# Layer with state-space, attention, product-key expert, gated convolution and MLP blocks

A Trainium2 kernel in Tile, and a series of changes to it. Each change is traced through the code, then its result is given.

The kernel runs one layer over 256 tokens and 2048 features, with features on the 128 partitions. `load_half` brings each weight half through the sync queue into `raw`; ScalarE copies the high part to `wh`, VectorE subtracts for the low part `wl`, and `mm3` accumulates three float32r matmuls in an `mm` bank of PSUM. Between these GEMM tiles `pump` runs small pieces from `todo`, paid for from `purse`, with their VectorE instructions placed behind the last split by `tc.issue_after`. In the expert part, `select` and `slots` choose experts, `gate_tokens` turns the choice into gates stored in the DRAM tile `gdr`, `up_tile` fills one `act` tile per group of eight blocks of 128 experts, and `weigh` and `down` consume the groups in order. Pool tags with fixed slot counts and the tracked dependencies of each tile order the engines.

## The inputs

The reference program's inputs, by name, type and shape:

~~~text
x: float32 [1, 256, 2048]
c: float32 [1, 2048]
w_ada: float32 [1, 2048, 12288]
b_ada: float32 [1, 12288]
norm1_g: float32 [1, 2048]
norm2_g: float32 [1, 2048]
w_in: float32 [1, 2048, 3608]
w_out: float32 [1, 2048, 2048]
beta_ssm: float32 [1, 1024]
beta_attn: float32 [1, 1024]
ssm_lam_re: float32 [1, 64, 64]
ssm_lam_im: float32 [1, 64, 64]
ssm_log_dt: float32 [1, 64]
ssm_b_re: float32 [1, 64, 64, 16]
ssm_b_im: float32 [1, 64, 64, 16]
ssm_c_re: float32 [1, 64, 16, 64]
ssm_c_im: float32 [1, 64, 16, 64]
ssm_d: float32 [1, 64, 16]
ssm_w_glu: float32 [1, 1024, 1024]
ssm_b_glu: float32 [1, 1024]
cmp_pe_k: float32 [1, 32, 128]
cmp_w1_k: float32 [1, 4096, 256]
cmp_w2_k: float32 [1, 256, 128]
cmp_pe_v: float32 [1, 32, 128]
cmp_w1_v: float32 [1, 4096, 256]
cmp_w2_v: float32 [1, 256, 128]
rel_bias: float32 [32, 8]
peer_w_q: float32 [1, 2048, 2048]
peer_k1: float32 [1, 128, 128]
peer_k2: float32 [1, 128, 128]
peer_u: float32 [1, 16384, 2048]
peer_v: float32 [1, 16384, 2048]
final_g: float32 [2048]
g_mix_2: float32 [1, 2048]
w_in_2: float32 [1, 2048, 4352]
w_gate_2: float32 [1, 2048, 6144]
b_gate_2: float32 [1, 6144]
b_glu_2: float32 [1, 1536]
w_dw_a_2: float32 [1, 31, 768]
b_dw_a_2: float32 [1, 768]
ln_g_a_2: float32 [1, 768]
ln_b_a_2: float32 [1, 768]
w_a_out_2: float32 [1, 768, 2048]
w_pool_grp_2: float32 [1, 4, 128, 128]
pool_scale_2: float32 [1, 512]
w_b_out_2: float32 [1, 512, 2048]
w_dw_c_2: float32 [1, 3, 768]
w_c_out_2: float32 [1, 768, 2048]
w_o_2: float32 [1, 2048, 2048]
g_mlp_2: float32 [1, 2048]
w_up_2: float32 [1, 2048, 8192]
w_down_2: float32 [1, 8192, 2048]
g_final_2: float32 [2048]
~~~

## The kernel

This version passes the check below. Parts that the changes do not touch are left out, as marked.

~~~python
from collections import deque
from contextlib import ExitStack
import concourse.bass as bass
from concourse import mybir
F32 = mybir.dt.float32
F32R = mybir.dt.float32r
BF16 = mybir.dt.bfloat16
I32 = mybir.dt.int32
U32 = mybir.dt.uint32
AF = mybir.ActivationFunctionType
OP = mybir.AluOpType
AX = mybir.AxisListType
PSUM = bass.MemoryType.PSUM
DRAM = bass.MemoryType.DRAM
L = 256
D = 2048
KD = 16
EPS = 1e-6
NEG = -1e30
LOG2E = 1.4426950408889634
LN2_HI = 0.693359375
LN2_LO = -2.12194440e-4
MAGIC = 12582912.0
GE = 8
PE_ADA = [4, 5, 6, 7, 0, 1, 2, 3, 8, 9, 10, 11]
DVE_ADA = list(range(48, 96))
NRAW, NW, NADR, NGT = 4, 3, 2, 18
NACT = 2
SLOW = ([1] * 9, [0] * 4, [0] * 6 + [1] * 2, [2] * 4, [1] * 16)
PEER_PUMP, MIX_PUMP = (2.6, 3.6), (1.8, 1.8, 2.0, 1.8)
VEC = {}
_at = 0
for _name, _n in (
    ("b_ada", 96), ("norm1", 16), ("norm2", 16), ("beta", 16), ("b_glu", 8), ("final", 16),
    ("g_mix", 16), ("b_gate", 48), ("b_glu2", 12), ("w_dw_a", 186), ("b_dw_a", 6), ("ln_g", 6),
    ("ln_b", 6), ("pool_scale", 4), ("w_dw_c", 18), ("g_mlp", 16), ("g_final", 16),
    ("pe_k", 32), ("pe_v", 32), ("ssm_d", 32),
):
    VEC[_name] = (_at, _n)
    _at += _n
NVEC = _at
CON = {}
_at = 0
for _name, _n in (
    ("ident", 128), ("iota", 128), ("valid", 30), ("decay", 64), ("invcnt", 64), ("rows32", 32),
    ("spread", 128), ("shift", 512), ("flip", 128), ("onehot", 384), ("fan", 256),
):
    CON[_name] = (_at, _n)
    _at += _n
NCON, NCON2 = CON["spread"][0], CON["flip"][0]
def program(tc, I, out):
    nc = tc.nc
    V, S, G, T = nc.vector, nc.scalar, nc.gpsimd, nc.tensor
    with ExitStack() as top:
        body(top, tc, nc, V, S, G, T, I, out)
def body(top, tc, nc, V, S, G, T, I, out):
    def pool(name, space=None, stack=top):
        kw = {} if space is None else {"space": space}
        if space != DRAM:
            kw["reuse_waits"] = "tile"
        return stack.enter_context(tc.tile_pool(name=name, bufs=1, **kw))
    cp = pool("cp")
    wp = pool("wp")
    hp = pool("hp")
    start_stack = ExitStack()
    banks = [start_stack.enter_context(tc.tile_pool(name="ps0", bufs=1, space=PSUM, reuse_waits="tile"))]
    dr = pool("dr", DRAM)
    uid = [0]
    def tl(p, shape, dt=F32, tag=None, bufs=1):
        uid[0] += 1
        return p.tile(shape, dt, name=f"{tag}_{uid[0]}", tag=tag, bufs=bufs)
    def mm_bank():
        return tl(banks[0], [128, 512], F32, "mm", 3)
    def aux_bank():
        return tl(banks[0], [128, 512], F32, "aux", 3 if len(banks) > 1 else 2)
    def acc_bank():
        return tl(banks[0], [128, 512], F32, "acc", 2)
    par = tl(cp, [128, 3, 32], F32, "par")
    nc.sync.dma_start(par, I["ssm_par"])
    con = tl(cp, [128, NCON], F32, "con")
    nc.sync.dma_start(con, I["con"][:, :NCON])
    vec = tl(cp, [128, NVEC], F32, "vec")
    nc.sync.dma_start(vec, I["vec"])
    def C(name):
        a, n = CON[name]
        return con[:, a:a + n]
    def VC(name):
        a, n = VEC[name]
        return vec[:, a:a + n]
    ident = C("ident")
    ones = tl(cp, [128, 128], F32, "ones")
    V.memset(ones, 1.0)
    todo = deque()
    fill = deque()
    purse = [0.0]
    slow = deque()
    def pump(us=2.8, nslow=1):
        if fill:
            fill.popleft()()
        purse[0] = min(purse[0] + us, 6.0)
        while todo and purse[0] > 0:
            cost, fn = todo.popleft()
            with tc.issue_after(last_split[0]):
                fn()
            purse[0] -= cost
        for _ in range(nslow):
            if slow:
                slow.popleft()()
    def flush(queue):
        while queue:
            fn = queue.popleft()
            (fn[1] if queue is todo else fn)()
    last_load, last_split = [None], [None]
    def ins_of(i):
        return getattr(i, "ins", i)
    def load_behind(dst, src):
        if last_load[0] is None:
            nc.sync.dma_start(dst, src)
        else:
            with tc.issue_after(ins_of(last_load[0])):
                nc.sync.dma_start(dst, src)
    def load_half(src):
        r = tl(wp, [128, 1024], F32, "raw", NRAW)
        last_load[0] = nc.sync.dma_start(r, src)
        wh = tl(wp, [128, 1024], F32R, "wh", NW)
        wl = tl(wp, [128, 1024], F32R, "wl", NW)
        S.activation(wh, r, AF.Copy)
        last_split[0] = ins_of(V.tensor_tensor(wl, r, wh.bitcast(F32), op=OP.subtract))
        return wh, wl
    def load_w(src):
        return [load_half(src[:, i * 1024:(i + 1) * 1024]) for i in range(2)]
    adp = [None]
    def big_raw():
        return tl(adp[0][0], [128, 2048], F32, "adr", adp[0][1])
    def block(halves, b):
        wh, wl = halves[b // 8]
        o = (b % 8) * 128
        return wh[:, o:o + 128], wl[:, o:o + 128]
    def mm3(p, w, x, st, sp):
        T.matmul(p, w[0], x[0], start=st, stop=False)
        T.matmul(p, w[0], x[1], start=False, stop=False)
        T.matmul(p, w[1], x[0], start=False, stop=sp)
    class Pair:
        def __init__(self, p, n, tag, bufs):
            self.h = [tl(p, [128, 8, L], F32R, tag, bufs) for _ in range((n + 7) // 8)]
            self.l = [tl(p, [128, 8, L], F32R, tag, bufs) for _ in range((n + 7) // 8)]
        def __getitem__(self, k):
            return self.h[k // 8][:, k % 8], self.l[k // 8][:, k % 8]
    def split(dst, src, eng=None):
        S.activation(dst[0], src, AF.Copy)
        V.tensor_tensor(dst[1], src, dst[0].bitcast(F32), op=OP.subtract)
    def gemm_tile(halves, blocks, x, ks=None):
        p = mm_bank()[:, :L]
        ks = list(range(len(blocks))) if ks is None else ks
        for i, (b, k) in enumerate(zip(blocks, ks)):
            mm3(p, block(halves, b), x[k], i == 0, i == len(blocks) - 1)
        return p
    def row_sum(acc):
        p = aux_bank()[:, :L]
        T.matmul(p, ones, acc, start=True, stop=True)
        return p
    def token_sum(acc):
        p = aux_bank()[:, :2]
        for i in range(2):
            T.matmul(p[:, i:i + 1], acc[:, 128 * i:128 * i + 128], ones[:, 0:1], start=True, stop=True)
        return p
    def small():
        return tl(cp, [128, 2], F32, "nsm", 12)
    def rsqrt_tok(m):
        y, t = small(), small()
        S.activation(y, m, AF.Sqrt)
        V.reciprocal(y, y)
        V.tensor_tensor(t, y, y, op=OP.mult)
        V.tensor_tensor(t, t, m, op=OP.mult)
        V.tensor_scalar(t, t, -0.5, 1.5, op0=OP.mult, op1=OP.add)
        V.tensor_tensor(y, y, t, op=OP.mult)
        return y
    def rstd_tok(p, n):
        m = small()
        V.tensor_scalar(m, p, 1.0 / n, EPS, op0=OP.mult, op1=OP.add)
        return rsqrt_tok(m)
    def spread_tok(y, turned=False):
        dg = tl(cp, [128, 2, 128], F32, "diag", 1)
        V.tensor_tensor(dg, ident.unsqueeze(1).to_broadcast([128, 2, 128]), y.unsqueeze(2).to_broadcast([128, 2, 128]),
                        op=OP.mult)
        p = aux_bank()[:, :L]
        T.matmul(p.rearrange("p (c j) -> p j c", j=4) if turned else p, ones, dg.rearrange("p i t -> p (i t)"),
                 start=True, stop=True)
        r = tl(cp, [128, L], F32, "nrm", 3)
        S.activation(r, p, AF.Copy)
        return r
    def rstd_of(acc, n, turned=False):
        return spread_tok(rstd_tok(token_sum(acc), n), turned)
    class SumSq:
        def __init__(self, scp):
            self.acc = tl(scp, [128, L], F32, "ssq", 2)
            self.scp = scp
            self.n = 0
        def add(self, src, scale=1.0, eng=V):
            if self.n == 0:
                S.activation(self.acc, src, AF.Square, scale=scale)
            else:
                t = tl(self.scp, [128, L], F32, "sqt", 2)
                S.activation(t, src, AF.Square, scale=scale)
                eng.tensor_tensor(self.acc, self.acc, t, op=OP.add)
            self.n += 1
    def scaled_pair(dst, src, gain, rstd, shift, scp):
        t = tl(scp, [128, L], F32, "hft", 2)
        V.scalar_tensor_tensor(t, src, gain, rstd, op0=OP.mult, op1=OP.mult)
        S.activation(dst[0], t, AF.Identity, bias=shift)
        V.scalar_tensor_tensor(dst[1], t, shift, dst[0].bitcast(F32), op0=OP.add, op1=OP.subtract)
    def gained(dst, src, gain):
        S.activation(dst[0], src, AF.Copy, scale=gain)
        V.scalar_tensor_tensor(dst[1], src, gain, dst[0].bitcast(F32), op0=OP.mult, op1=OP.subtract)
# ... lines 215 to 219 left out
    def xtile():
        return tl(cp, [128, 8, L], F32, "b8", 3)
# ... lines 222 to 230 left out
    def early_raw():
        n = turn[0] = turn[0] + 1
        if n % 4 == 3:
            return [xtile().rearrange("p a b -> p (a b)")]
        if n % 4 == 0:
            return [tl(kp, [128, 1024], F32, "t4", 2) for _ in range(2)]
        return [big_raw()]
    def ada_parts(b, early=False):
# ... lines 239 to 257 left out
        return [lambda c=c: part(c) for c in range(4)]
    def ada_block(b, early=True):
        for fn in ada_parts(b, early):
            fn()
    def cb_make():
        cb = xtile().rearrange("p a b -> p (a b)")
        nc.sync.dma_start(cb, I["c"].to_broadcast([128, D]))
        sg = big_raw()
        S.activation(sg, cb, AF.Sigmoid)
        V.tensor_tensor(cb, cb, sg, op=OP.mult)
        return cb
    def ada_tile(j):
        raw = big_raw()
        load_behind(raw, I["w_ada_dve"][DVE_ADA.index(j)])
        V.scalar_tensor_tensor(raw, raw, 1.0, cb, op0=OP.mult, op1=OP.mult, accum_out=ada[:, j:j + 1])
# ... lines 273 to 322 left out
    def smx(n, dt=F32):
        return tl(sp_, [128, n], dt, f"sm{n}", {32: 24, 64: 8, 96: 16}[n])
    def sm():
        return smx(32)
    lr, li, ld = par[:, 0], par[:, 1], par[:, 2]
    def tt(o, a, b, op):
        V.tensor_tensor(o, a, b, op=op)
        return o
    def expo(x, n_=32):
        def sm(dt=F32):
            return smx(n_, dt)
        t = sm()
# ... lines 335 to 340 left out
        V.scalar_tensor_tensor(r, n, -LN2_LO, r, op0=OP.mult, op1=OP.add)
        q = sm()
        V.tensor_scalar(q, r, 1.0 / 5040, None, op0=OP.mult)
        for cf in (1.0 / 720, 1.0 / 120, 1.0 / 24, 1.0 / 6, 0.5, 1.0):
            V.scalar_tensor_tensor(q, q, cf, r, op0=OP.add, op1=OP.mult)
        V.tensor_scalar(n, n, 127.0, 8388608.0, op0=OP.add, op1=OP.mult)
        ni = sm(I32)
        V.tensor_copy(ni, n)
        V.scalar_tensor_tensor(q, q, 1.0, ni.bitcast(F32), op0=OP.add, op1=OP.mult)
        return q
    def sincos(x, n_):
        def sm(dt=F32):
            return smx(n_, dt)
        n = sm()
        V.tensor_scalar(n, x, 0.6366197723675814, MAGIC, op0=OP.mult, op1=OP.add)
        V.tensor_scalar(n, n, -MAGIC, None, op0=OP.add)
        r = sm()
        V.scalar_tensor_tensor(r, n, -1.5703125, x, op0=OP.mult, op1=OP.add)
        V.scalar_tensor_tensor(r, n, -4.837512969970703125e-4, r, op0=OP.mult, op1=OP.add)
        V.scalar_tensor_tensor(r, n, -7.54978995489188216e-8, r, op0=OP.mult, op1=OP.add)
        q = sm(I32)
        V.tensor_copy(q, n)
        q1 = sm(I32)
        V.tensor_single_scalar(q1, q, 1, op=OP.bitwise_and)
        q2 = sm(I32)
        V.tensor_scalar(q2, q, 1, 1, op0=OP.arith_shift_right, op1=OP.bitwise_and)
        qx = sm(I32)
        V.tensor_tensor(qx, q1, q2, op=OP.bitwise_xor)
        z = sm()
        tt(z, r, r, OP.mult)
        s = sm()
        V.tensor_scalar(s, z, -1.9515295891e-4, 8.3321608736e-3, op0=OP.mult, op1=OP.add)
        tt(s, s, z, OP.mult)
        V.scalar_tensor_tensor(s, s, -1.6666654611e-1, z, op0=OP.add, op1=OP.mult)
        V.scalar_tensor_tensor(s, s, 1.0, r, op0=OP.add, op1=OP.mult)
        c = sm()
        V.tensor_scalar(c, z, 2.443315711809948e-5, -1.388731625493765e-3, op0=OP.mult, op1=OP.add)
        tt(c, c, z, OP.mult)
        V.scalar_tensor_tensor(c, c, 4.166664568298827e-2, z, op0=OP.add, op1=OP.mult)
        V.scalar_tensor_tensor(c, c, -0.5, z, op0=OP.add, op1=OP.mult)
        V.tensor_scalar(c, c, 1.0, None, op0=OP.add)
        so, co = sm(), sm()
        V.tensor_copy(so, s)
        V.copy_predicated(so, q1, c)
        V.tensor_copy(co, c)
        V.copy_predicated(co, q1, s)
        f = sm()
        V.tensor_copy(f, q2)
        V.tensor_scalar(f, f, -2.0, 1.0, op0=OP.mult, op1=OP.add)
        tt(so, so, f, OP.mult)
        f2 = sm()
        V.tensor_copy(f2, qx)
        V.tensor_scalar(f2, f2, -2.0, 1.0, op0=OP.mult, op1=OP.add)
        tt(co, co, f2, OP.mult)
        return so, co
    def cmul(ore, oim, are, aim, bre, bim, t1, t2, minus=None, eng=V):
        eng.tensor_tensor(t1, are, bre, op=OP.mult)
        eng.tensor_tensor(t2, aim, bim, op=OP.mult)
        eng.tensor_tensor(ore, t1, t2, op=OP.subtract)
        eng.tensor_tensor(t1, are if minus is None else minus, bim, op=OP.mult)
        eng.tensor_tensor(t2, aim, bre, op=OP.mult)
        eng.tensor_tensor(oim, t1, t2, op=OP.add if minus is None else OP.subtract)
    def ssm_params():
        dt = expo(ld)
        xm = smx(64)
        tt(xm[:, 0:32], lr, dt, OP.mult)
        V.tensor_scalar(xm[:, 32:64], xm[:, 0:32], 4.0, None, op0=OP.mult)
        mags = expo(xm, 64)
        mag = mags[:, 0:32]
        th = smx(96)
        tt(th[:, 0:32], li, dt, OP.mult)
        V.tensor_scalar(th[:, 32:64], th[:, 0:32], 4.0, None, op0=OP.mult)
        V.tensor_scalar(th[:, 64:96], th[:, 0:32], 32.0, None, op0=OP.mult)
        sns, css = sincos(th, 96)
        sn, cs = sns[:, 0:32], css[:, 0:32]
        apow = tl(pr_, [128, 3, 5, 32], F32, "apow")
        V.memset(apow[:, 0, 0], 1.0)
        V.memset(apow[:, 1, 0], 0.0)
        a_re, a_im = apow[:, 0, 1], apow[:, 1, 1]
        tt(a_re, mag, cs, OP.mult)
        tt(a_im, mag, sn, OP.mult)
        t1, t2 = sm(), sm()
        for k in (2, 3, 4):
            cmul(apow[:, 0, k], apow[:, 1, k], apow[:, 0, k - 1], apow[:, 1, k - 1], a_re, a_im, t1, t2)
        V.tensor_scalar(apow[:, 2], apow[:, 0], -1.0, None, op0=OP.mult)
        nr, den = sm(), sm()
        V.tensor_scalar(nr, a_re, -1.0, None, op0=OP.add)
        tt(den, lr, lr, OP.mult)
        tt(t1, li, li, OP.mult)
        tt(den, den, t1, OP.add)
        V.reciprocal(den, den)
        wt = tl(pr_, [128, 4, 2, 32], F32, "wt")
        tt(t1, nr, lr, OP.mult)
        tt(t2, a_im, li, OP.mult)
        tt(t1, t1, t2, OP.add)
        tt(wt[:, 3, 0], t1, den, OP.mult)
        tt(t1, a_im, lr, OP.mult)
        tt(t2, nr, li, OP.mult)
        tt(t1, t1, t2, OP.subtract)
        tt(wt[:, 3, 1], t1, den, OP.mult)
        for j in (2, 1, 0):
            cmul(wt[:, j, 0], wt[:, j, 1], wt[:, j + 1, 0], wt[:, j + 1, 1], a_re, a_im, t1, t2)
        mag4 = tl(ssm_keep, [128, 32], F32, "mag4")
        V.tensor_copy(mag4, mags[:, 32:64])
        ph = tl(ssm_keep, [128, 2, 2, 32, 8], F32, "ph")
        for lev in range(2):
            P_ = ph[:, lev]
            V.memset(P_[:, 0, :, 0:1], 1.0)
            V.memset(P_[:, 1, :, 0:1], 0.0)
            n = 1
            er, ei = css[:, 32 + 32 * lev:64 + 32 * lev], sns[:, 32 + 32 * lev:64 + 32 * lev]
            for s in range(3):
                if s:
                    fr, fi = sm(), sm()
                    cmul(fr, fi, er, ei, er, ei, t1, t2)
                    er, ei = fr, fi
                erb = er.unsqueeze(2).to_broadcast([128, 32, n])
                eib = ei.unsqueeze(2).to_broadcast([128, 32, n])
                u1, u2 = tl(sp_, [128, 32, 4], F32, "pht", 2)[:, :, :n], tl(sp_, [128, 32, 4], F32, "pht", 2)[:, :, :n]
                cmul(P_[:, 0, :, n:2 * n], P_[:, 1, :, n:2 * n], P_[:, 0, :, 0:n], P_[:, 1, :, 0:n], erb, eib, u1, u2)
                n *= 2
        wd = tl(dr, [4, 2, 2, 32, 64], F32, "wd")
        for h in range(2):
            p = aux_bank()[:, :128]
            T.transpose(p, wt.rearrange("p j r q -> p (j r q)")[:, h * 128:(h + 1) * 128], ident)
            o = tl(sp_, [128, 128], F32, "wdt", 2)
            S.activation(o, p, AF.Copy)
            for j in range(4):
                nc.scalar.dma_start(wd[2 * h + j // 2, :, j % 2].rearrange("s q p -> q s p"),
                                    o[32 * j:32 * j + 32, :].rearrange("q (s p) -> q s p", s=2))
        return apow, wt, mag4, ph, wd
    u_block(0)
    apow, wt, mag4, ph, wd = ssm_params()
    tmp_stack.close()
    pt_ = pool("ssmq", stack=pre_stack)
    def ssm_pre(t):
        q0 = 4 * t
# ... lines 478 to 486 left out
        bp = op[:, 640:768].rearrange("p (r i h) -> p r i h", r=2, i=4)
        pw = aux_bank().rearrange("p (r x) -> p r x", r=2)
        T.matmul(pw.rearrange("p r x -> p (r x)"), spread[0:8], w8.rearrange("p r x -> p (r x)"), start=True, stop=True)
        t1, t2 = (tl(pt_, [128, L], F32, "pt", 2) for _ in range(2))
        cmul(bop[:, 0], bop[:, 1], pw[:, 0], pw[:, 1], bw[:, 0], bw[:, 1], t1, t2)
        def a_(r):
            return apow[:, r, :, q0:q0 + 4].rearrange("p k i -> p i k").unsqueeze(3).to_broadcast([128, 4, 5, 16])
        def c_(r):
            return cst[:, r].unsqueeze(2).to_broadcast([128, 4, 5, 16])
        v1, v2 = (tl(pt_, [128, 4, 5, 16], F32, "ct", 2) for _ in range(2))
        cmul(cop[:, 0], cop[:, 1], a_(0), a_(1), c_(0), c_(1), v1, v2, minus=a_(2), eng=G)
        u1, u2 = tl(pt_, [128, 4, 16], F32, "bt", 2), tl(pt_, [128, 4, 16], F32, "bt", 2)
        def w_(r):
            return wt[:, 3, r, q0:q0 + 4].unsqueeze(2).to_broadcast([128, 4, 16])
        cmul(bst[:, 0], bst[:, 1], w_(0), w_(1), bp[:, 0], bp[:, 1], u1, u2, eng=G)
        return bop, cop, bst
    ops = []
    for b in range(1, 4):
        ops += [ssm_pre(t) for t in range(3 * b - 3, min(3 * b, 8))]
        u_block(b)
    pre_stack.close()
    sp_ = pool("ssm", stack=ssm_stack)
    FULL = list(range(16))
    z8 = xtile()
# ... lines 511 to 513 left out
    def t1k():
        return tl(sp_, [128, L], F32, "t1", 9)
    def by_row(d, q):
        return d[q].rearrange("j h i c -> (h i) j c")
    def ssm_store_u(t, p):
        u = t1k().rearrange("p (j c) -> p j c", j=4)
        S.activation(u, p.rearrange("p (c j) -> p j c", j=4), AF.Copy)
        for q in range(2):
            nc.scalar.dma_start(by_row(udr[t], q), u[64 * q:64 * q + 64])
        nc.gpsimd.dma_start(bias[:, t], udr[t].rearrange("q j h i c -> (q j h) (i c)"))
# ... lines 524 to 552 left out
        def ph_(lev, r):
            p = ph[:, lev, r, q0:q0 + 4]
            return (p.unsqueeze(2) if lev == 0 else p.unsqueeze(3)).to_broadcast([128, 4, 8, 8])
        def v8(x):
            return x.rearrange("p (i a b) -> p i a b", i=4, a=8)
# ... lines 558 to 574 left out
        def c63(x):
            return x.rearrange("p (i c) -> p i c", i=4)[:, :, 0:63]
# ... lines 577 to 730 left out
    def q_tile(f):
        qy[f] = tl(ap_, [128, L], F32, "qy", 11)
        S.activation(qy[f], gemm_tile(load_w(win[9 + f]), FULL, h1), AF.Copy, scale=128.0 ** -0.5)
        pump(0, SLOW[2][f])
# ... lines 735 to 814 left out
    compressed(1)
    zp = Pair(hp, 8, "hp", 4)
    for t in range(8):
        split(zp[t], z8[:, t])
    ss_s = SumSq(norm)
    zm = Pair(hp, 8, "hp", 4)
    for c in range(4):
        hv = load_w(I["w_glu"][c])
        for f in range(2):
# ... lines 824 to 830 left out
            mixed[t] = zm[t]
            gained([v.rearrange("p (c j) -> p j c", j=4) for v in zm[t]], o.rearrange("p (j c) -> p j c", j=4),
                   VC("beta")[:, t:t + 1])
        if c == 0:
# ... lines 835 to 839 left out
        elif c == 2:
            attend_b(7)
        pump(0, SLOW[3][c])
    g1 = tl(cp, [128, 16], F32, "g1")
    V.tensor_tensor(g1, ada[:, 32:48], VC("b_ada")[:, 32:48], op=OP.add)
    xs = [xtile() for _ in range(2)]
    for i in range(2):
        nc.sync.dma_start(xs[i], I["x"][:, i * 8:(i + 1) * 8, :])
    ss2 = SumSq(norm)
    def out_tile(d):
        hv = load_w(I["w_out"][d])
        p = mm_bank().rearrange("p (s t) -> p s t", s=2)
        for s in (1, 0):
            for k in range(8 * s, 8 * s + 8):
                mm3(p[:, s], block(hv, k), mixed[k], k == 8 * s, k == 8 * s + 7)
        return p
    ahead = deque([out_tile(0)])
    rs = [None, rstd_of(ss_a.acc, 1024)]
    for d in range(16):
        if d < 15:
            ahead.append(out_tile(d + 1))
        if d == 0:
            rs[0] = rstd_of(ss_s.acc, 1024, True)
        p = ahead.popleft()
        xt = xs[d // 8][:, d % 8]
        t1, t2 = tl(ap_, [128, L], F32, "t1", 8), tl(ap_, [128, L], F32, "t1", 8)
        V.tensor_tensor(t1, p[:, 1], rs[1], op=OP.mult)
        V.tensor_tensor(t2, p[:, 0], rs[0], op=OP.mult)
        G.tensor_tensor(t1, t1, t2, op=OP.add)
        V.scalar_tensor_tensor(xt, t1, g1[:, d:d + 1], xt, op0=OP.mult, op1=OP.add)
        ss2.add(xt, eng=G if d < 15 else V)
        pump(0, SLOW[4][d])
    flush(slow)
    gain2 = tl(cp, [128, 16], F32, "gain2")
    V.tensor_tensor(gain2, ada[:, 64:80], VC("b_ada")[:, 64:80], op=OP.add)
    V.scalar_tensor_tensor(gain2, gain2, 1.0, VC("norm2"), op0=OP.add, op1=OP.mult)
    sh2 = tl(cp, [128, 16], F32, "sh2")
    V.tensor_tensor(sh2, ada[:, 48:64], VC("b_ada")[:, 48:64], op=OP.add)
    rstd2 = rstd_of(ss2.acc, D)
    b1.close()
    pp = ExitStack()
    pe = pool("pe", stack=pp)
    xdr = tl(dr, [128, 16, L], F32, "xdr")
    for i in range(2):
        nc.sync.dma_start(xdr[:, 8 * i:8 * i + 8], xs[i])
    h2 = Pair(hp, 16, "hp", 4)
    for k in range(KD):
        scaled_pair(h2[k], xs[k // 8][:, k % 8], gain2[:, k:k + 1], rstd2, sh2[:, k:k + 1], norm)
    acts = {}
    eslot = tl(pe, [128, 3, L], F32, "eslot")
    se_stack = ExitStack()
    se_ = pool("sel", stack=se_stack)
    keys = tl(se_, [128, 2, 128], F32, "keys")
    nc.sync.dma_start(keys, I["peer_keys"])
    iota = C("iota")
    iota16 = tl(se_, [128, 16], BF16, "iota16")
    V.tensor_copy(iota16, iota[:, 0:16])
    v12 = [tl(se_, [128, 8, 2, 16], F32, "v12", 2) for _ in range(2)]
    i12 = [tl(se_, [128, 8, 2, 16], U32, "i12", 2) for _ in range(2)]
    sv = [tl(se_, [128, 8, 16], F32, "sv", 2) for _ in range(2)]
    si = [tl(se_, [128, 8, 16], U32, "si", 2) for _ in range(2)]
    def top16(vals, idx, src, n):
        V.max(vals[:, 0:8], src)
        V.max_index(idx[:, 0:8], vals[:, 0:8], src)
        rest = tl(se_, [128, 128], F32, "rest", 2)[:, :n]
        V.match_replace(rest, vals[:, 0:8], src, -3.0e38)
        V.max(vals[:, 8:16], rest)
        V.max_index(idx[:, 8:16], vals[:, 8:16], rest)
    def select(hd, q1, q2):
        for i in range(2):
            p = aux_bank()[:, :256]
            T.matmul(p[:, 0:128], q1[:, i * 128:(i + 1) * 128], keys[:, 0], start=True, stop=True)
            T.matmul(p[:, 128:256], q2[:, i * 128:(i + 1) * 128], keys[:, 1], start=True, stop=True)
            sc = tl(se_, [128, 2, 128], F32, "sc", 2)
            S.activation(sc.rearrange("p a b -> p (a b)"), p, AF.Copy)
            for a in range(2):
                yield
                top16(v12[i][:, hd, a], i12[i][:, hd, a], sc[:, a], 128)
            yield
            cand = tl(se_, [128, 88], F32, "cand", 2)
            for r0, nr, w, at in ((0, 1, 16, 0), (1, 3, 8, 16), (4, 12, 4, 40)):
                V.tensor_tensor(cand[:, at:at + nr * w].rearrange("p (r c) -> p r c", r=nr),
                                v12[i][:, hd, 0, r0:r0 + nr].unsqueeze(2).to_broadcast([128, nr, w]),
                                v12[i][:, hd, 1, 0:w].unsqueeze(1).to_broadcast([128, nr, w]), op=OP.add)
            top16(sv[i][:, hd], si[i][:, hd], cand, 88)
            yield
    esel = [tl(se_, [128, 3, 128], F32, "esel", 2) for _ in range(2)]
    def slots(i, h0, nh):
        n = 16 * nh
        heads = slice(h0, h0 + nh)
        es = esel[i][:, :, 16 * h0:16 * h0 + n]
        pos = si[i][:, heads].rearrange("p h s -> p (h s)")
        sh = tl(se_, [128, 3, n], U32, "sh", 1)
        V.tensor_single_scalar(sh[:, 0], pos, 3, op=OP.logical_shift_right)
        V.tensor_single_scalar(sh[:, 1], pos, 2, op=OP.logical_shift_right)
        V.tensor_copy(sh[:, 2], pos)
        f = tl(se_, [128, 3, n], F32, "shf", 1)
        V.tensor_copy(f, sh)
        r, u, w = (tl(se_, [128, n], F32, f"rc{m}", 1) for m in range(3))
        V.tensor_scalar(r, f[:, 1], -6.0, 0.0, op0=OP.add, op1=OP.max)
        V.scalar_tensor_tensor(r, f[:, 0], -1.0, r, op0=OP.add, op1=OP.max)
        V.tensor_scalar(u, r, 4.0, 24.0, op0=OP.mult, op1=OP.add)
        V.tensor_scalar(w, r, 8.0, 8.0, op0=OP.mult, op1=OP.add)
        V.tensor_tensor(u, u, w, op=OP.min)
        V.scalar_tensor_tensor(u, r, 16.0, u, op0=OP.mult, op1=OP.min)
        yield
        rc = tl(se_, [128, 2, n], BF16, "rc", 1)
        V.tensor_copy(rc[:, 0], r)
        V.tensor_tensor(rc[:, 1], f[:, 2], u, op=OP.subtract)
        num = tl(se_, [128, nh, 2, 16], BF16, "num", 1)
        V.tensor_copy(num, i12[i][:, heads])
        for a in range(2):
            yield
            hot = tl(se_, [128, n, 16], BF16, "hot", 1)
            V.tensor_tensor(hot, rc[:, a].unsqueeze(2).to_broadcast([128, n, 16]),
                            iota16.unsqueeze(1).to_broadcast([128, n, 16]), op=OP.is_equal)
            h4 = hot.rearrange("p (h s) r -> p h s r", h=nh)
            V.tensor_tensor(h4, h4, num[:, :, a].unsqueeze(2).to_broadcast([128, nh, 16, 16]), op=OP.mult)
            yield
            for m in (8, 4, 2):
                V.tensor_tensor(hot[:, :, 0:m], hot[:, :, 0:m], hot[:, :, m:2 * m], op=OP.add)
            V.tensor_tensor(es[:, a], hot[:, :, 0], hot[:, :, 1], op=OP.add)
        yield
        e = sv[i][:, heads]
        top = tl(se_, [128, nh], F32, "first", 1)
        V.tensor_copy(top, e[:, :, 0])
        V.tensor_tensor(e, e, top.unsqueeze(2).to_broadcast([128, nh, 16]), op=OP.subtract)
        S.activation(e, e, AF.Exp)
        se = tl(se_, [128, nh], F32, "se", 1)
        V.tensor_reduce(se, e, axis=AX.X, op=OP.add)
        V.reciprocal(se, se)
        V.tensor_tensor(es[:, 2].rearrange("p (h s) -> p h s", h=nh), e, se.unsqueeze(2).to_broadcast([128, nh, 16]), op=OP.mult)
        yield
        if h0 + nh < 8:
            return
        p = aux_bank()[:, :384].rearrange("p (a t) -> p a t", a=3)
        for a in range(3):
            T.transpose(p[:, a], esel[i][:, a], ident)
        S.activation(eslot[:, :, i * 128:(i + 1) * 128], p, AF.Copy)
    def in_pieces(run, n, cost):
        for _ in range(n):
            todo.append((cost, lambda: next(run, None)))
    NG = 128 // GE
    gdr = tl(dr, [32, 128, 128, 8], F32, "gdr")
    AHEAD = 5
    def up_tile(g, e):
        if e == 0:
            acts[g] = tl(pe, [128, GE, L], F32, "act", AHEAD)
        p = gemm_tile(load_w(I["peer_u"][g * GE + e]), FULL, h2)
        S.activation(acts[g][:, e], p, AF.Gelu_apprx_tanh)
    def gate_tokens(b):
        st = tl(se_, [128, 128, 8], F32, "gst", 2)
        for q in range(2):
            t = 8 * b + 4 * q
            oh2 = tl(se_, [128, 4, 128], F32, "oh2", 2)
            oh1 = tl(se_, [128, 4, 128], F32, "oh1", 2)
            io = iota.unsqueeze(1)
            V.tensor_tensor(oh2, io.to_broadcast([128, 4, 128]), eslot[:, 1, t:t + 4].unsqueeze(2).to_broadcast([128, 4, 128]),
                            op=OP.is_equal)
            V.tensor_tensor(oh1[:, 0:NACT], io.to_broadcast([128, NACT, 128]),
                            eslot[:, 0, t:t + NACT].unsqueeze(2).to_broadcast([128, NACT, 128]), op=OP.is_equal)
            for j in range(4):
                g_ = eslot[:, 2, t + j:t + j + 1]
                if j < NACT:
                    S.activation(oh1[:, j], oh1[:, j], AF.Copy, scale=g_)
                else:
                    V.tensor_scalar(oh1[:, j], iota, eslot[:, 0, t + j:t + j + 1], g_, op0=OP.is_equal, op1=OP.mult)
            p = aux_bank().rearrange("p (t e) -> p t e", t=4)
            for j in range(4):
                T.matmul(p[:, j], oh2[:, j], oh1[:, j], start=True, stop=True)
            S.activation(st[:, :, 4 * q:4 * q + 4], p.rearrange("p t e -> p e t"), AF.Copy)
        nc.sync.dma_start(gdr[b], st)
    def weigh(g):
        gt = tl(pw, [128, 32, GE, 8], F32, "p8", 4)
        nc.sync.dma_start(gt, gdr[:, :, g * GE:(g + 1) * GE, :].rearrange("b p e t -> p b e t"))
        a = acts.pop(g)
        w = Pair(pw, GE, "p8", 4)
        for q in range(4):
            sl = slice(q * GE // 4, (q + 1) * GE // 4)
            V.tensor_tensor(a[:, sl].rearrange("p e (b t) -> p e b t", t=8), a[:, sl].rearrange("p e (b t) -> p e b t", t=8),
                            gt[:, :, sl].rearrange("p b e t -> p e b t"), op=OP.mult)
            S.activation(w.h[0][:, sl], a[:, sl], AF.Copy)
            V.tensor_tensor(w.l[0][:, sl], a[:, sl], w.h[0][:, sl].bitcast(F32), op=OP.subtract)
        return w
    def down(src, w, d_done):
        for dp in range(8):
            hv = load_w(src[dp])
            for f in range(2):
                p = gemm_tile(hv, list(range(8 * f, 8 * f + 8)), w)
                d_done(2 * dp + f, p)
    ups = deque((g, e) for g in range(NG) for e in range(GE))
    for hd in range(8):
        qs = []
        for a in range(2):
            q = tl(se_, [128, L], F32, "pq", 4)
            S.activation(q, gemm_tile(load_w(I["peer_w_q"][2 * hd + a]), FULL, h2), AF.Copy)
            qs.append(q)
            pump(PEER_PUMP[0])
        in_pieces(select(hd, *qs), 8, 0.9)
        if hd >= 2:
            up_tile(*ups.popleft())
            pump(PEER_PUMP[0])
        if hd % 4 == 3:
            for i in range(2):
                in_pieces(slots(i, hd - 3, 4), 8, 0.9)
    for b in range(32):
        todo.append((2.4, lambda b=b: gate_tokens(b)))
    while todo:
        up_tile(*ups.popleft())
        pump(PEER_PUMP[1])
    se_stack.close()
    pw = pool("pw", stack=pp)
    while len(ups) > (NG - AHEAD) * GE:
        up_tile(*ups.popleft())
    ss3, ss4 = SumSq(norm), SumSq(norm)
    gmix = tl(cp, [128, 16], F32, "gmix")
    V.tensor_tensor(gmix, VC("final"), VC("g_mix"), op=OP.mult)
    last = {}
    def moe_done(d, p):
        xt = xs[d // 8][:, d % 8]
        if g == 0:
            S.activation(xt, p, AF.Copy)
            return
        if g < NG - 1:
            V.tensor_tensor(xt, p, xt, op=OP.add)
            if g == NG - 2:
                V.scalar_tensor_tensor(xt, xt, g2[:, d:d + 1], last["x"][d // 8][:, d % 8], op0=OP.mult, op1=OP.add)
            return
        V.scalar_tensor_tensor(xt, p, g2[:, d:d + 1], xt, op0=OP.mult, op1=OP.add)
        eng = G if d < 14 else V
        ss3.add(xt, eng=eng)
        ss4.add(xt, scale=VC("final")[:, d:d + 1], eng=eng)
        gained(last["h"][d], xt, gmix[:, d:d + 1])
    adp[0] = pw, 1
    g2 = tl(cp, [128, 16], F32, "g2")
    for g in range(NG):
        w = weigh(g)
        if 1 <= g <= 8:
            for j in range(2):
                ada_tile(78 + 2 * g + j)
        if g == NG - 2:
            V.tensor_tensor(g2, ada[:, 80:96], VC("b_ada")[:, 80:96], op=OP.add)
            last["x"] = [tl(pe, [128, 8, L], F32, "act", AHEAD) for _ in range(2)]
            for i in range(2):
                nc.sync.dma_start(last["x"][i], xdr[:, 8 * i:8 * i + 8])
        if g == NG - 1:
            h = last["h"] = Pair(hp, 16, "hp", 4)
        down(I["peer_v"][g], w, moe_done)
        for e in range(GE):
            if ups:
                up_tile(*ups.popleft())
    p3 = token_sum(ss3.acc)
    m4 = small()
    V.tensor_scalar(m4, p3, EPS / D, EPS * EPS, op0=OP.mult, op1=OP.add)
    V.scalar_tensor_tensor(m4, token_sum(ss4.acc), 1.0 / D, m4, op0=OP.mult, op1=OP.add)
    rab = spread_tok(rsqrt_tok(m4))
    ra = spread_tok(rstd_tok(p3, D))
    pp.close()
    p2_ = ExitStack()
    b2 = pool("b2", stack=p2_)
    abc = Pair(b2, 16, "B8", 4)
    early_stack = ExitStack()
    b2e = pool("b2e", stack=early_stack)
    def u1():
        return tl(b2e, [128, L], F32, "u1", 8)
    def later(cost, fn, *a, **kw):
        todo.append((cost, lambda: fn(*a, **kw)))
    r2 = tl(b2e, [128, L], F32, "r2")
    V.tensor_tensor(r2, rab, rab, op=OP.mult)
    def rescale(k):
        xt = xs[k // 8][:, k % 8]
        V.scalar_tensor_tensor(xt, xt, VC("final")[:, k:k + 1], ra, op0=OP.mult, op1=OP.mult)
    w_in2 = I["w_in2"]
    ua = tl(b2e, [128, 6, 30 + L], F32, "ua")
    V.memset(ua[:, :, 0:30], 0.0)
    va = tl(b2e, [128, 6, L], F32, "va")
    mu = tl(b2e, [128, L], F32, "mu")
    wa = VC("w_dw_a").rearrange("p (i k) -> p i k", i=6)
    def conv_a(i):
        def first():
            V.tensor_scalar(va[:, i], ua[:, i, 0:L], wa[:, i, 0:1], VC("b_dw_a")[:, i:i + 1], op0=OP.mult, op1=OP.add)
        def tap(k):
            V.scalar_tensor_tensor(va[:, i], ua[:, i, k:k + L], wa[:, i, k:k + 1], va[:, i], op0=OP.mult, op1=OP.add)
        def total():
            if i == 0:
                V.tensor_copy(mu, va[:, 0])
            else:
                V.tensor_tensor(mu, mu, va[:, i], op=OP.add)
        later(0.4, first)
        for k in range(1, 31):
            later(0.35, tap, k)
        later(0.35, total)
    for i in range(6):
        pa = gemm_tile(load_w(w_in2[2 * i]), FULL, h)
        ta = u1()
        V.tensor_tensor(ta, pa, rab, op=OP.mult)
        pump(MIX_PUMP[0])
        pg = gemm_tile(load_w(w_in2[2 * i + 1]), FULL, h)
        sg = u1()
        V.tensor_tensor(sg, pg, rab, op=OP.mult)
        S.activation(sg, sg, AF.Sigmoid, bias=VC("b_glu2")[:, 6 + i:7 + i])
        V.scalar_tensor_tensor(ua[:, i, 30:], ta, VC("b_glu2")[:, i:i + 1], sg, op0=OP.add, op1=OP.mult)
        pump(MIX_PUMP[0])
        conv_a(i)
    for k in range(KD):
# ... lines 1145 to 1147 left out
    for i in range(6):
        gc = u1()
        S.activation(gc, gemm_tile(load_w(w_in2[12 + 2 * i]), FULL, h), AF.Copy)
        pump(MIX_PUMP[1])
        px = gemm_tile(load_w(w_in2[13 + 2 * i]), FULL, h)
        cin = tl(b2e, [128, 2 + L], F32, "cin", 2)
# ... lines 1154 to 1160 left out
        V.tensor_tensor(co, co, rab, op=OP.mult)
        convs.append(co)
        pump(MIX_PUMP[1] - 0.8)
    for i in range(6):
        t = u1()
        V.tensor_tensor(t, gemm_tile(load_w(w_in2[24 + i]), FULL, h), convs[i], op=OP.mult)
        split(abc[10 + i], t)
        pump(MIX_PUMP[0])
    wg = tl(b2e, [128, 4, 128], F32, "wg")
    nc.sync.dma_start(wg, I["w_pool"])
    def pooled(g, zb):
        w = 2 << g
# ... lines 1173 to 1194 left out
    def ln_mean():
        ln["mean"] = tl(b2e, [128, L], F32, "mu2")
        S.activation(ln["mean"], row_sum(mu), AF.Copy, scale=1.0 / 768)
        ln["ss"] = SumSq(norm)
    def ln_center(i):
        V.tensor_tensor(va[:, i], va[:, i], ln["mean"], op=OP.subtract)
        ln["ss"].add(va[:, i])
    def ln_rstd():
        ln["r"] = rstd_of(ln["ss"].acc, 768)
    def ln_silu(i):
        t = u1()
        V.scalar_tensor_tensor(t, va[:, i], VC("ln_g")[:, i:i + 1], ln["r"], op0=OP.mult, op1=OP.mult)
        sg = u1()
        S.activation(sg, t, AF.Sigmoid, bias=VC("ln_b")[:, i:i + 1])
        V.scalar_tensor_tensor(t, t, VC("ln_b")[:, i:i + 1], sg, op0=OP.add, op1=OP.mult)
        split(abc[i], t)
# ... lines 1211 to 1218 left out
    def gate_row(d):
        gates[d] = []
        for b in range(3):
            gt = tl(b2, [128, L], F32, "gt", NGT)
            V.tensor_tensor(gt, gemm_tile(load_w(I["w_gate"][3 * d + b]), FULL, h), rab, op=OP.mult)
            S.activation(gt, gt, AF.Sigmoid, bias=VC("b_gate")[:, 16 * b + d:16 * b + d + 1])
            gates[d].append(gt)
            if todo:
                pump(MIX_PUMP[2])
# ... lines 1228 to 1267 left out
    def mlp_up(g):
        hid[g] = Pair(ml, 8, "hid", 6)
        for e in range(8):
            p = gemm_tile(load_w(I["w_up"][8 * g + e]), FULL, hm)
            t = tl(ml, [128, L], F32, "m1", 4)
            V.tensor_tensor(t, p, r5, op=OP.mult)
            V.scalar_tensor_tensor(t, t, 0.0, t, op0=OP.max, op1=OP.mult)
            split(hid[g][e], t)
    mlp_up(0)
    for g in range(8):
        if g + 1 < 8:
            mlp_up(g + 1)
        def mlp_done(d, p, last=(g == 7)):
            xt = xs[d // 8][:, d % 8]
            V.tensor_tensor(xt, p, xt, op=OP.add)
            if last:
                ss6.add(xt)
                S.activation(xt, xt, AF.Copy, scale=VC("g_final")[:, d:d + 1])
# ... lines 1286 to 1293 left out
def _fm(w, blocks=None):
    import numpy as np
    k, f = w.shape
    return np.ascontiguousarray(w.reshape(k // 128, 128, f // 128, 128).transpose(2, 1, 0, 3)).reshape(f // 128, 128, k)
def _cols(v):
    return v.reshape(-1, 128).T
def _spread(w, axis):
    import numpy as np
    w = np.moveaxis(w, axis, 0)
    v = w.reshape((-1, 4, 2, 16) + w.shape[1:])
    v = np.moveaxis(v, 1, 3).reshape(w.shape)
    return np.moveaxis(v, 0, axis)
def layout(a):
# ... lines 1307 to 1329 left out
    r["w_out"] = _fm(np.concatenate([_spread(w[:1024], 0), w[1024:]]))
    def st(v):
        return v.reshape(32, 2, 64).transpose(1, 2, 0).reshape(128, 32)
    ldt = np.broadcast_to(a["ssm_log_dt"][0][:, None], (64, 64))
# ... lines 1334 to 1405 left out
def kernel(**inputs):
# ... lines 1407 to 1412 left out
    I = {k[3:]: nc.dram_tensor(k, v.shape, mybir.dt.from_np(v.dtype), kind="ExternalInput").ap() for k, v in arrays.items()}
    out = nc.dram_tensor("out_0", (16, 128, L), F32, kind="ExternalOutput").ap()
# ... lines 1415 to 1420 left out
~~~

## The check

Each version is built for the chip and then run in the instruction-level simulator with its race detector on. The run must end, and the outputs must be finite and agree with the reference within bounds. A version can fail by a data race (a PSUM bank conflict among them), a semaphore race, a deadlock, NaN or inf, wrong values, a read of memory that it has not written, or a refusal by the build. The simulator fills memory that was never written with NaN and refuses most reads of bytes that still belong to an earlier tile. Tile gives a tile its slot at its first write; tiles of one tag take their slots in the order in which the code first writes them, while other ready work may be reordered; a deadlock over slots is found when the kernel is built.

## Change 1, to the kernel above

This one passes the check and is taken as given; some later changes start from it.

~~~diff
--- before.py
+++ after.py
@@ -1016,7 +1016,7 @@
         w = Pair(pw, GE, "p8", 4)
         for q in range(4):
             sl = slice(q * GE // 4, (q + 1) * GE // 4)
-            V.tensor_tensor(a[:, sl].rearrange("p e (b t) -> p e b t", t=8), a[:, sl].rearrange("p e (b t) -> p e b t", t=8),
+            V.tensor_tensor(a[:, sl].rearrange("p e (b t) -> p e b t", t=16), a[:, sl].rearrange("p e (b t) -> p e b t", t=16),
                             gt[:, :, sl].rearrange("p b e t -> p e b t"), op=OP.mult)
             S.activation(w.h[0][:, sl], a[:, sl], AF.Copy)
             V.tensor_tensor(w.l[0][:, sl], a[:, sl], w.h[0][:, sl].bitcast(F32), op=OP.subtract)
~~~

## Change 2, on top of change 1

~~~diff
--- before.py
+++ after.py
@@ -25,9 +25,9 @@
 PE_ADA = [4, 5, 6, 7, 0, 1, 2, 3, 8, 9, 10, 11]
 DVE_ADA = list(range(48, 96))
 NRAW, NW, NADR, NGT = 4, 3, 2, 18
-NACT = 2
+GATE_COST, LEAD = 1.8, 2
 SLOW = ([1] * 9, [0] * 4, [0] * 6 + [1] * 2, [2] * 4, [1] * 16)
-PEER_PUMP, MIX_PUMP = (2.6, 3.6), (1.8, 1.8, 2.0, 1.8)
+PEER_PUMP, MIX_PUMP = (2.6, 3.6, 3.6), (1.8, 1.8, 2.0, 1.8)
 VEC = {}
 _at = 0
 for _name, _n in (
@@ -980,37 +980,51 @@
         for _ in range(n):
             todo.append((cost, lambda: next(run, None)))
     NG = 128 // GE
-    gdr = tl(dr, [32, 128, 128, 8], F32, "gdr")
+    gdr = tl(dr, [16, 128, 128, 16], F32, "gdr")
+    gst = {}
     AHEAD = 5
     def up_tile(g, e):
         if e == 0:
             acts[g] = tl(pe, [128, GE, L], F32, "act", AHEAD)
         p = gemm_tile(load_w(I["peer_u"][g * GE + e]), FULL, h2)
         S.activation(acts[g][:, e], p, AF.Gelu_apprx_tanh)
-    def gate_tokens(b):
-        st = tl(se_, [128, 128, 8], F32, "gst", 2)
-        for q in range(2):
-            t = 8 * b + 4 * q
-            oh2 = tl(se_, [128, 4, 128], F32, "oh2", 2)
-            oh1 = tl(se_, [128, 4, 128], F32, "oh1", 2)
-            io = iota.unsqueeze(1)
-            V.tensor_tensor(oh2, io.to_broadcast([128, 4, 128]), eslot[:, 1, t:t + 4].unsqueeze(2).to_broadcast([128, 4, 128]),
-                            op=OP.is_equal)
-            V.tensor_tensor(oh1[:, 0:NACT], io.to_broadcast([128, NACT, 128]),
-                            eslot[:, 0, t:t + NACT].unsqueeze(2).to_broadcast([128, NACT, 128]), op=OP.is_equal)
-            for j in range(4):
-                g_ = eslot[:, 2, t + j:t + j + 1]
-                if j < NACT:
-                    S.activation(oh1[:, j], oh1[:, j], AF.Copy, scale=g_)
-                else:
-                    V.tensor_scalar(oh1[:, j], iota, eslot[:, 0, t + j:t + j + 1], g_, op0=OP.is_equal, op1=OP.mult)
-            p = aux_bank().rearrange("p (t e) -> p t e", t=4)
-            for j in range(4):
-                T.matmul(p[:, j], oh2[:, j], oh1[:, j], start=True, stop=True)
-            S.activation(st[:, :, 4 * q:4 * q + 4], p.rearrange("p t e -> p e t"), AF.Copy)
-        nc.sync.dma_start(gdr[b], st)
+    rows = deque()
+    def gate_rows(q):
+        t = 4 * q
+        io = iota.unsqueeze(1).to_broadcast([128, 4, 128])
+        def fan(col):
+            return col[:, t:t + 4].unsqueeze(2).to_broadcast([128, 4, 128])
+        oh2 = tl(ga, [128, 4, 128], F32R, "oh2", LEAD + 1)
+        oh1 = tl(ga, [128, 4, 128], F32, "oh1", 2)
+        row = tl(ga, [128, 4, 2, 128], F32R, "row", LEAD + 1)
+        V.tensor_tensor(oh1, io, fan(eslot[:, 0]), op=OP.is_equal)
+        V.tensor_tensor(oh2, io, fan(eslot[:, 1]), op=OP.is_equal)
+        for j in range(4):
+            S.activation(row[:, j, 0], oh1[:, j], AF.Copy, scale=gh[:, t + j:t + j + 1].bitcast(F32))
+        G.tensor_tensor(row[:, :, 1], oh1, fan(gl), op=OP.mult)
+        rows.append((oh2, row))
+    def gate_tokens(q):
+        if q % 4 == 0:
+            gst[0] = tl(ga, [128, 128, 16], F32, "gst", 2)
+        oh2, row = rows.popleft()
+        for i in range(2):
+            p = aux_bank().rearrange("p (t a e) -> p t a e", t=2, a=2)
+            for j in range(2):
+                T.matmul(p[:, j].rearrange("p a e -> p (a e)"), oh2[:, 2 * i + j],
+                         row[:, 2 * i + j].rearrange("p a e -> p (a e)"), start=True, stop=True)
+            at = 4 * (q % 4) + 2 * i
+            o = gst[0][:, :, at:at + 2].rearrange("p e t -> p t e")
+            S.activation(o, p[:, :, 0], AF.Copy)
+            V.tensor_tensor(o, p[:, :, 1], o, op=OP.add)
+        if q % 4 == 3:
+            nc.sync.dma_start(gdr[q // 4], gst[0])
+    def gate_step(q):
+        if q >= LEAD:
+            gate_tokens(q - LEAD)
+        if q < 64:
+            gate_rows(q)
     def weigh(g):
-        gt = tl(pw, [128, 32, GE, 8], F32, "p8", 4)
+        gt = tl(pw, [128, 16, GE, 16], F32, "p8", 4)
         nc.sync.dma_start(gt, gdr[:, :, g * GE:(g + 1) * GE, :].rearrange("b p e t -> p b e t"))
         a = acts.pop(g)
         w = Pair(pw, GE, "p8", 4)
@@ -1042,12 +1056,21 @@
         if hd % 4 == 3:
             for i in range(2):
                 in_pieces(slots(i, hd - 3, 4), 8, 0.9)
-    for b in range(32):
-        todo.append((2.4, lambda b=b: gate_tokens(b)))
     while todo:
         up_tile(*ups.popleft())
         pump(PEER_PUMP[1])
     se_stack.close()
+    ga_stack = ExitStack()
+    ga = pool("gates", stack=ga_stack)
+    gh, gl = tl(ga, [128, L], F32R, "gh"), tl(ga, [128, L], F32, "gl")
+    S.activation(gh, eslot[:, 2], AF.Copy)
+    V.tensor_tensor(gl, eslot[:, 2], gh.bitcast(F32), op=OP.subtract)
+    for q in range(64 + LEAD):
+        todo.append((GATE_COST, lambda q=q: gate_step(q)))
+    while todo:
+        up_tile(*ups.popleft())
+        pump(PEER_PUMP[2])
+    ga_stack.close()
     pw = pool("pw", stack=pp)
     while len(ups) > (NG - AHEAD) * GE:
         up_tile(*ups.popleft())
~~~

The change moves gate building into a new pool `gates` after `sel` closes, splits each gate into two parts, stages rows two steps ahead, and stores `gdr` in blocks of 16 tokens. Two things are to be checked: whether the `up_tile` calls made before the first `weigh` stay within the `act` slots, and whether each `oh2` and `row` keeps its slot until `gate_tokens` has read it.

`act` has `AHEAD` = 5 slots and a tile spans eight `up_tile` calls, so 40 calls fit. The `hd` loop makes 6 and queues 96 pieces of 0.9. Its pumps from `hd` 1 on pay at most 6.0 + 19 × 2.6 = 55.4, so at least 34 pieces remain, which take 9 calls at four each. The 66 gate steps of 1.8 run two per pump, four in the first from a full purse: 32 calls or more. Call 41 opens a sixth tile before `weigh(0)`.

`oh2` and `row` have 3 slots. Step q runs `gate_tokens(q - 2)` before `gate_rows(q)`, and row q takes the slot of row q − 3, read in step q − 1. This place holds.

The `Gelu_apprx_tanh` of call 41 waits for an `act` slot, so calls 41 to 43 keep the three `mm` banks. Call 44 keeps two `wh` tiles and call 45's first half the third, so its second half cannot split. `tc.issue_after(last_split[0])` puts the next steps' VectorE adds behind that split, and their `aux` banks stay full. `gdr` stays incomplete, and `weigh(0)`, which loads all 16 blocks, never frees `act`.

Verdict: it deadlocks.

Result: the version deadlocked.

~~~text
DeadlockException: Deadlock detected!
Tile act_2005_11494 (needed by I-11556, InstActivation from kernel.py::990) is waiting for a slot of tag 'act' of pool 'pe' (bufs=5); all of that tag's slots are held by act_1256_6844, act_1472_8309, act_1582_9019, act_1723_9844, act_1864_10669.
Tile mm_2064_11815 (needed by I-11816, InstMatmult from kernel.py::140) is waiting for a slot of tag 'mm' of pool 'ps' (bufs=3); all of that tag's slots are held by mm_2012_11507, mm_2029_11609, mm_2047_11713.
Tile wh_2080_11915 (needed by I-11917, InstActivation from kernel.py::127) is waiting for a slot of tag 'wh' of pool 'wp' (bufs=3); all of that tag's slots are held by wh_2059_11805, wh_2062_11811, wh_2077_11909.
[cut]
~~~

## Change 3, on top of change 1

~~~diff
--- before.py
+++ after.py
@@ -25,9 +25,9 @@
 PE_ADA = [4, 5, 6, 7, 0, 1, 2, 3, 8, 9, 10, 11]
 DVE_ADA = list(range(48, 96))
 NRAW, NW, NADR, NGT = 4, 3, 2, 18
-NACT = 2
+GATE_COST, LEAD = 1.8, 1
 SLOW = ([1] * 9, [0] * 4, [0] * 6 + [1] * 2, [2] * 4, [1] * 16)
-PEER_PUMP, MIX_PUMP = (2.6, 3.6), (1.8, 1.8, 2.0, 1.8)
+PEER_PUMP, MIX_PUMP = (2.6, 3.6, 3.6), (1.8, 1.8, 2.0, 1.8)
 VEC = {}
 _at = 0
 for _name, _n in (
@@ -980,37 +980,51 @@
         for _ in range(n):
             todo.append((cost, lambda: next(run, None)))
     NG = 128 // GE
-    gdr = tl(dr, [32, 128, 128, 8], F32, "gdr")
+    gdr = tl(dr, [16, 128, 128, 16], F32, "gdr")
+    gst = {}
     AHEAD = 5
     def up_tile(g, e):
         if e == 0:
             acts[g] = tl(pe, [128, GE, L], F32, "act", AHEAD)
         p = gemm_tile(load_w(I["peer_u"][g * GE + e]), FULL, h2)
         S.activation(acts[g][:, e], p, AF.Gelu_apprx_tanh)
-    def gate_tokens(b):
-        st = tl(se_, [128, 128, 8], F32, "gst", 2)
-        for q in range(2):
-            t = 8 * b + 4 * q
-            oh2 = tl(se_, [128, 4, 128], F32, "oh2", 2)
-            oh1 = tl(se_, [128, 4, 128], F32, "oh1", 2)
-            io = iota.unsqueeze(1)
-            V.tensor_tensor(oh2, io.to_broadcast([128, 4, 128]), eslot[:, 1, t:t + 4].unsqueeze(2).to_broadcast([128, 4, 128]),
-                            op=OP.is_equal)
-            V.tensor_tensor(oh1[:, 0:NACT], io.to_broadcast([128, NACT, 128]),
-                            eslot[:, 0, t:t + NACT].unsqueeze(2).to_broadcast([128, NACT, 128]), op=OP.is_equal)
-            for j in range(4):
-                g_ = eslot[:, 2, t + j:t + j + 1]
-                if j < NACT:
-                    S.activation(oh1[:, j], oh1[:, j], AF.Copy, scale=g_)
-                else:
-                    V.tensor_scalar(oh1[:, j], iota, eslot[:, 0, t + j:t + j + 1], g_, op0=OP.is_equal, op1=OP.mult)
-            p = aux_bank().rearrange("p (t e) -> p t e", t=4)
-            for j in range(4):
-                T.matmul(p[:, j], oh2[:, j], oh1[:, j], start=True, stop=True)
-            S.activation(st[:, :, 4 * q:4 * q + 4], p.rearrange("p t e -> p e t"), AF.Copy)
-        nc.sync.dma_start(gdr[b], st)
+    rows = deque()
+    def gate_rows(q):
+        t = 4 * q
+        io = iota.unsqueeze(1).to_broadcast([128, 4, 128])
+        def fan(col):
+            return col[:, t:t + 4].unsqueeze(2).to_broadcast([128, 4, 128])
+        oh2 = tl(ga, [128, 4, 128], F32R, "oh2", LEAD + 1)
+        oh1 = tl(ga, [128, 4, 128], F32, "oh1", 2)
+        row = tl(ga, [128, 4, 2, 128], F32R, "row", LEAD + 1)
+        V.tensor_tensor(oh1, io, fan(eslot[:, 0]), op=OP.is_equal)
+        V.tensor_tensor(oh2, io, fan(eslot[:, 1]), op=OP.is_equal)
+        for j in range(4):
+            S.activation(row[:, j, 0], oh1[:, j], AF.Copy, scale=gh[:, t + j:t + j + 1].bitcast(F32))
+        G.tensor_tensor(row[:, :, 1], oh1, fan(gl), op=OP.mult)
+        rows.append((oh2, row))
+    def gate_tokens(q):
+        if q % 4 == 0:
+            gst[0] = tl(ga, [128, 128, 16], F32, "gst", 2)
+        oh2, row = rows.popleft()
+        for i in range(2):
+            p = aux_bank().rearrange("p (t a e) -> p t a e", t=2, a=2)
+            for j in range(2):
+                T.matmul(p[:, j].rearrange("p a e -> p (a e)"), oh2[:, 2 * i + j],
+                         row[:, 2 * i + j].rearrange("p a e -> p (a e)"), start=True, stop=True)
+            at = 4 * (q % 4) + 2 * i
+            o = gst[0][:, :, at:at + 2].rearrange("p e t -> p t e")
+            S.activation(o, p[:, :, 0], AF.Copy)
+            V.tensor_tensor(o, p[:, :, 1], o, op=OP.add)
+        if q % 4 == 3:
+            nc.sync.dma_start(gdr[q // 4], gst[0])
+    def gate_step(q):
+        if q >= LEAD:
+            gate_tokens(q - LEAD)
+        if q < 64:
+            gate_rows(q)
     def weigh(g):
-        gt = tl(pw, [128, 32, GE, 8], F32, "p8", 4)
+        gt = tl(pw, [128, 16, GE, 16], F32, "p8", 4)
         nc.sync.dma_start(gt, gdr[:, :, g * GE:(g + 1) * GE, :].rearrange("b p e t -> p b e t"))
         a = acts.pop(g)
         w = Pair(pw, GE, "p8", 4)
@@ -1042,12 +1056,21 @@
         if hd % 4 == 3:
             for i in range(2):
                 in_pieces(slots(i, hd - 3, 4), 8, 0.9)
-    for b in range(32):
-        todo.append((2.4, lambda b=b: gate_tokens(b)))
     while todo:
         up_tile(*ups.popleft())
         pump(PEER_PUMP[1])
     se_stack.close()
+    ga_stack = ExitStack()
+    ga = pool("gates", stack=ga_stack)
+    gh, gl = tl(ga, [128, L], F32R, "gh"), tl(ga, [128, L], F32, "gl")
+    S.activation(gh, eslot[:, 2], AF.Copy)
+    V.tensor_tensor(gl, eslot[:, 2], gh.bitcast(F32), op=OP.subtract)
+    for q in range(64 + LEAD):
+        todo.append((GATE_COST, lambda q=q: gate_step(q)))
+    while todo:
+        up_tile(*ups.popleft())
+        pump(PEER_PUMP[2])
+    ga_stack.close()
     pw = pool("pw", stack=pp)
     while len(ups) > (NG - AHEAD) * GE:
         up_tile(*ups.popleft())
~~~

The change moves gate building into a new pool `gates` after `sel` closes, splits each gate into two parts, stages rows one step ahead, and stores `gdr` in blocks of 16 tokens. Two things are to be checked: whether two slots each of `oh2` and `row` suffice for the order in `gate_step`, and whether the `act` slots hold every tile that `up_tile` writes before the first `weigh`.

`gate_step(q)` calls `gate_tokens(q - 1)` and then `gate_rows(q)`, and `rows` is popped in queueing order. `oh2` and `row` have `LEAD + 1` = 2 slots. Row q needs the slot of row q − 2, whose matmuls were issued in step q − 1, so two slots suffice.

`act` has 5 slots of eight `up_tile` calls each, 40 in all. The `hd` loop makes 6 calls; for its 96 pieces of 0.9 the purse takes in at most 6.0 + 19 × 2.6 = 55.4 there, so at least 34 remain and take 9 calls or more. The 65 gate steps of 1.8 against 3.6 per pump run four at most in the first call and two in each later one: 32 calls or more. That makes at least 47 before `weigh(0)`.

Call 41's activation waits for a sixth `act` slot. Calls 41 to 43 hold the three `mm` banks, call 44 holds two `wh` tiles and call 45's first half the third. Call 45's second split cannot start, and `raw` fills behind it. `pump` places the following steps' VectorE compares and adds behind that split, so `gdr` is never complete. `weigh(0)` loads all of its blocks before it can release an `act` tile, which closes the circle.

Verdict: it deadlocks.

Result: the version deadlocked.

~~~text
DeadlockException: Deadlock detected!
Tile act_2007_11504 (needed by I-11566, InstActivation from kernel.py::990) is waiting for a slot of tag 'act' of pool 'pe' (bufs=5); all of that tag's slots are held by act_1256_6844, act_1472_8309, act_1584_9029, act_1725_9854, act_1866_10679.
Tile mm_2066_11826 (needed by I-11827, InstMatmult from kernel.py::140) is waiting for a slot of tag 'mm' of pool 'ps' (bufs=3); all of that tag's slots are held by mm_2014_11517, mm_2031_11620, mm_2049_11723.
Tile wh_2082_11925 (needed by I-11927, InstActivation from kernel.py::127) is waiting for a slot of tag 'wh' of pool 'wp' (bufs=3); all of that tag's slots are held by wh_2061_11816, wh_2064_11822, wh_2079_11919.
[cut]
~~~

## Change 4, to the kernel above

~~~diff
--- before.py
+++ after.py
@@ -422,7 +422,6 @@
         t1, t2 = sm(), sm()
         for k in (2, 3, 4):
             cmul(apow[:, 0, k], apow[:, 1, k], apow[:, 0, k - 1], apow[:, 1, k - 1], a_re, a_im, t1, t2)
-        V.tensor_scalar(apow[:, 2], apow[:, 0], -1.0, None, op0=OP.mult)
         nr, den = sm(), sm()
         V.tensor_scalar(nr, a_re, -1.0, None, op0=OP.add)
         tt(den, lr, lr, OP.mult)
~~~

The change removes from `ssm_params` the instruction that writes the negated copy of `apow[:, 0]` into `apow[:, 2]`. Two things are to be checked: whether every part of `apow` that `ssm_pre` reads through `a_` has been written before that read, and whether the operand given to `cmul` as `minus` holds the values that the imaginary part of `cop` needs.

`apow` is `[128, 3, 5, 32]`. In `ssm_params` two `V.memset` calls write power 0 of parts 0 and 1, `tt(a_re, ...)` and `tt(a_im, ...)` write power 1, and the `cmul` loop over `k in (2, 3, 4)` writes the other powers. Parts 0 and 1 are complete over all 32 columns. No instruction left in `ssm_params` writes part 2. `a_(r)` reads `apow[:, r, :, q0:q0 + 4]`, so `a_(0)` and `a_(1)` find written data and `a_(2)` does not.

`ssm_pre` gives `minus=a_(2)` to the `cmul` for `cop` on `G`. Its first three instructions need only parts 0 and 1. The fourth multiplies `minus` by `bim`, and it needs the negated real part there, so that the closing subtract makes `cop[:, 1]` equal to −(a_re·c_im + a_im·c_re).

The first call, `ssm_pre(0)` with `q0` = 0, reaches this fourth instruction with part 2 of `apow` never written, and the simulator refuses the read. On a chip the operand would be whatever bytes SBUF held, so `cop` would be wrong there as well.

Verdict: it reads memory that it has not written, or goes out of bounds.

Result: the version read memory that it had not written, or went out of bounds.

~~~text
RuntimeError: Attempt to read data for sbuf tensor apow_100_484 (id: 95) accessed memory that's uninitialized
~~~
